# A change to a kernel

A Trainium2 kernel in raw Bass. Each change is traced through the code before it is run; then its result is given, and at the end why.

## The inputs

From the reference program:

~~~python
D_MODEL = 1024
BATCH = 1
SEQ = 256
DEPTH = 1
MEM_LEN = 256
D_MIX = D_MODEL
D_RWKV = D_MIX // 2
D_CONV = D_MIX - D_RWKV
RWKV_HEAD = 64
RWKV_HEADS = D_RWKV // RWKV_HEAD
CONV_WIDTH = 31
DECAY_LORA = 64
AAA_LORA = 64
MV_LORA = 32
GATE_LORA = 128
XA_HEADS = 4
XA_HEAD_DIM = D_MODEL // XA_HEADS
D_FF = -(-8 * D_MODEL // (3 * 256)) * 256
RMS_EPS = 1e-6
LN_EPS = 1e-5
GN_EPS = 64e-5
DECAY_SCALE = math.exp(-0.5)
N_RWKV_COLS = 3 * D_RWKV + DECAY_LORA + AAA_LORA + GATE_LORA
N_IN_FIRST = 2 * D_CONV + N_RWKV_COLS
N_IN_REST = N_IN_FIRST + MV_LORA
DEPTH_2 = 2
N_MIXERS = 2
N_A_LAYERS = (DEPTH_2 + N_MIXERS - 1) // N_MIXERS
N_B_LAYERS = DEPTH_2 // N_MIXERS
ATTN_HEAD_DIM = 128
ATTN_HEADS = D_MODEL // ATTN_HEAD_DIM
MOBA_BLOCK = 256
MOBA_TOPK = 3
Q_CHUNK = 128
ROPE_THETA = 10000.0
SSM_EXPAND = 2
SSM_D_INNER = SSM_EXPAND * D_MODEL
SSM_HEAD_DIM = 64
SSM_HEADS = SSM_D_INNER // SSM_HEAD_DIM
SSM_GROUPS = 8
SSM_HEADS_PER_GROUP = SSM_HEADS // SSM_GROUPS
def setup_inputs(seed=0):
    out = dict(first_inputs(seed))
    for name, value in second_inputs(seed + 1).items():
        if name != "x":
            out[name + "_2"] = value
    return out
def setup_inputs(seed=0):
    import zlib
    import numpy as np
    out = dict(_drawn_inputs(seed))
    spreads = {}
    factors = {'conv_ln_b': 3.551,
     'k_k': 7.281,
     'lnx_b': 4.956,
     'ffn1_norm_2': 3.38,
     'ffn2_norm_2': 3.835,
     'attn_q_norm_2': 8.0,
     'attn_k_norm_2': 8.0,
     'ssm_conv_b_2': 4.496,
     'ssm_norm_2': 8.103}
    for name, (base, spread) in spreads.items():
        noise = np.random.default_rng([zlib.crc32(name.encode()), seed]).standard_normal(out[name].shape)
        drawn = base * np.exp(spread * noise) if base else spread * noise
        out[name] = __import__('jax').numpy.asarray(drawn.astype(out[name].dtype))
    for name, factor in factors.items():
        out[name] = (out[name] * factor).astype(out[name].dtype)
    return out
~~~

## The kernel

This version passes the check below. Parts that the changes do not touch are left out, as marked.

~~~python
import math
from collections import namedtuple
from contextlib import ExitStack
import concourse.bass as bass
from concourse import mybir
F32 = mybir.dt.float32
F32R = mybir.dt.float32r
I32 = mybir.dt.int32
ALU = mybir.AluOpType
ACT = mybir.ActivationFunctionType
AX = mybir.AxisListType
P = 128
T = 256
TT = T // P
D = 1024
KC = D // P
FF = 2816
NB = FF // 256
HD = 64
CK = 64
NCK = T // CK
G = 8
# ... lines 23 to 42 left out
def offsets(table):
    at, out = 0, {}
    for name, width in table:
        out[name] = (at, width)
        at += width
    return out, at
PAT, NP_ = offsets(PCOLS)
RAT, NR_ = offsets(PROWS)
CAT, NC_ = offsets(CCOLS)
def build_program(nc, W, cols, rows, post_gains, consts, x_in, mem_in, pos_in, out):
    with ExitStack() as ctx:
# ... lines 54 to 67 left out
        sg_t = sb("silu_gate", 1024)
        sg = sg_t[:].rearrange("p (q n) -> p q n", q=2)
# ... lines 70 to 81 left out
        PS = ctx.enter_context(nc.psum_tensor("PS", [P, 8, 512], F32))
        def pc(name, i=0, n=1):
            at = PAT[name][0] + i
            return ptab[:, at:at + n]
        def row(name):
            at, w = RAT[name]
            return rtab[:, at:at + w]
        def cn(name, i=0, n=None):
            at, w = CAT[name]
            n = w if n is None else n
            return ctab[:, at + i:at + i + n]
        ident = cn("ident")
# ... lines 94 to 101 left out
        def region(at, words):
            assert at + words <= ARENA, (at, words)
            return arena[:, at:at + words]
        o = 0
        pin_r = region(o, 3598); o += 3598
        pin = pin_r[:, 0:2056].rearrange("p (q c t) -> p q c t", q=4, c=2)
        Pc = pin_r[:, 2056:3096].rearrange("p (s t) -> p s t", s=16)
        bonus = pin_r[:, 0:1024]
        Q_r = region(o, 3584); o += 3584
        Q = Q_r.rearrange("p (c t) -> p c t", c=14)
        r_f, k_f, v_f = Q_r[:, 0:1024], Q_r[:, 1024:2048], Q_r[:, 2048:3072]
        conv = region(o, 1024); o += 1024
        usig = conv
        MEM = region(o, 2048).rearrange("p (t d) -> p t d", t=TT)
        glu = region(o, 1024); o += 1024
        decay = region(o, 1024); o += 1024
        a_f = region(o, 1024); o += 1024
        g_f = region(o, 1024); o += 1024
        kk = region(o, 1024); o += 1024
        V_t = region(o, 1024).rearrange("p (t d) -> p t d", t=TT); o += 1024
        K_t = xn_t[:, 0:1024].rearrange("p (t d) -> p t d", t=TT)
        B_t = xn_t[:, 1024:2048].rearrange("p (t d) -> p t d", t=TT)
        kept = [region(o + 512 * i, 512) for i in range(8)]; o += 8 * 512
        invP = arena[:, o - 4 * 512:o - 2 * 512]
        newton = arena[:, o - 6 * 512:o - 4 * 512]
# ... lines 127 to 134 stand in the diff
        tmp = region(o, 1024); o += 1024
        tmpb = V_t.rearrange("p t d -> p (t d)")
        NLs, Xis = (NL, k_f[:, 0:512]), (Xi, k_f[:, 512:1024])
        Loffs, Qis = (Loff, a_f[:, 0:512]), (Qi, a_f[:, 512:1024])
        YF_r = xn_t[:]
        YF = YF_r.rearrange("p (c t) -> p c t", c=KC)
        qT = region(0, 2048).rearrange("p (c t) -> p c t", c=KC)
        kT2 = region(2048, 2048).rearrange("p (c t) -> p c t", c=KC)
        v2 = region(4096, 2048).rearrange("p (t d) -> p t d", t=TT)
        q_r = region(6144, 2048)
        k_r = region(8192, 2048)
        kmT = region(14336, 2048).rearrange("p (c t) -> p c t", c=KC)
        vm = region(16384, 2048).rearrange("p (t d) -> p t d", t=TT)
        prob = region(10240, 2048).rearrange("p (s m) -> p s m", s=8)
        probT = region(12288, 2048).rearrange("p (h k t) -> p h k t", h=4, k=2)
        rt1 = region(14336, 2048)
        rt2 = region(16384, 2048)
        o = 0
        xsT_r = region(o, 4096); o += 4096
        xsT = xsT_r.rearrange("p (c t) -> p c t", c=16)
        y_s = xsT_r.rearrange("p (t d) -> p t d", t=TT)
        bcT = region(o, 4096).rearrange("p (c t) -> p c t", c=16); o += 4096
        xtok_r = region(o, 4096); o += 4096
        xtok = xtok_r.rearrange("p (t d) -> p t d", t=TT)
        z_r = region(o, 4096); o += 4096
        z_s = z_r.rearrange("p (t d) -> p t d", t=TT)
        Btok = region(o, 1024).rearrange("p (g n) -> p g n", g=G); o += 1024
# ... lines 162 to 164 left out
        xdt = region(o, 512).rearrange("p (q n) -> p q n", q=2); o += 512
        xdec = region(o, 512).rearrange("p (q n) -> p q n", q=2); o += 512
        stT = region(o, 512).rearrange("p (q n) -> p q n", q=2); o += 512
        dx = region(o, 512).rearrange("p (q n) -> p q n", q=2); o += 512
        junk = region(o, 256); o += 256
# ... lines 170 to 174 left out
        nacs, dec0, eacs = sm(64), sm(32), sm(32)
        cvar, cstd, crstd, bst, bag = sm(2), sm(2), sm(2), sm(12), sm(4)
        ymean, ynvar, ynstd, ynrstd = sm(16), sm(16), sm(16), sm(16)
        ysms, ysstd, ysr = sm(16), sm(16), sm(16)
        NAMES = ("half_done hi_ready lo_ready hT_hi g_mult g_hi_ready yf_ready yf_hi o_hi o_ready ysT_hi "
                 "conv1_ready rounded_ready warm_ready x_part y_first g_dx dsplit_hi gain_loaded gain_read "
                 "params_loaded x_loaded mem_loaded pos_loaded out_stored dve_step ssq_ready ms_ready "
                 "std_ready xn_ready xT_ready hT_ready silu_ready act_ready yssq_ready yms_ready ystd_ready "
# ... lines 183 to 189 stand in the diff
                 "invP_ready rk_ready g_sum qk_evac qk_sq qk_ms qk_std qk_roped qkT_done qkT_ready v_ready "
                 "ang_ready trig_ready dt_done dt_abs dt_exp dt_ln aneg dta_ready acs_done acs_ready decay2_done "
                 "conv4_ready xbc_ready z_ready2 sT_done sT_ready g_cb g_lt g_w g_y g_st g_stready g_xdt g_xdec "
                 "g_yev ys_sq ys_ms ys_std ysn_ready ysT_done ysT_ready").split()
        S = namedtuple("Signals", NAMES)(*[sem(n) for n in NAMES])
        loaded = [sem(f"loaded{r}") for r in range(R)]
        def done(eng, name, slot, i=0):
            eng.wait_ge(S.half_done, LOOP * i + 2 * (FIRST[name] + slot) + 2)
        def ffn_half(f, kind, b):
            at = {"G": 3 * b - 1 if b else 0, "U": 3 * b if b else 1, "D": 3 * b + 4 if b < NB - 1 else 32}[kind]
            return 2 * (FIRST[f"ffn{f}"] + at)
# ... lines 201 to 203 left out
        def _(pool):
            tt = nc.gpsimd.tensor_tensor
            c16 = lambda ap: ap.rearrange("p (s t) -> p s t", s=16)
            for k in range(3):
# ... lines 208 to 211 left out
                pool.dma_start(post_gain[:], post_gains[k:k + 1, :].broadcast_to([P, D])).then_inc(S.gain_loaded, 16)
                if k == 0:
                    for n in range(7):
                        if n == 3:
                            pool.wait_ge(S.kkraw_ready, 1)
                            tt(tmp, kk, kk, ALU.mult).then_inc(S.kksq_ready, 1)
# ... lines 218 to 222 left out
                    pool.wait_ge(S.bonus_in, 1)
                    pool.wait_ge(S.scan_done, 1)
                    tt(c16(r_f), c16(r_f), Pc[:, :, 1:65], ALU.mult)
                    pool.wait_ge(S.invP_ready, 1)
                    tt(k_f, k_f, invP, ALU.mult).then_inc(S.rk_ready, 1)
                    pool.wait_ge(S.kk_used, 1)
                    tt(c16(kk), c16(kk), Pc[:, :, 0:64], ALU.mult).then_inc(S.rk_ready, 1)
# ... lines 230 to 236 stand in the diff
            for q, src in enumerate((q_r, k_r)):
                s4 = src.rearrange("p (t h d) -> p t h d", t=TT, h=8)
                w2 = rt2.rearrange("p (t h d) -> p t h d", t=TT, h=8)
                pool.wait_ge(S.qk_normed, q + 1)
                if q:
                    pool.wait_ge(S.qk_roped, q)
                for t in range(TT):
                    sin = tr[:, 0, t, :].unsqueeze(1).broadcast_to([P, 8, 64])
# ... lines 245 to 251 left out
            b4 = lambda ap: ap.unsqueeze(2).broadcast_to([P, 4, 64])
# ... lines 253 to 257 left out
            for n in range(2 * G):
                g, t = n // 2, n % 2
                b = n % 2
                gs = slice(g * 256, (g + 1) * 256)
# ... lines 262 to 295 left out
        def _(pe):
            mm = nc.tensor.matmul
            def norm(k, src=xn):
                pe.wait_ge(S.xn_ready, 4 * k + 2)
                for c in range(KC):
                    if c == 2:
                        pe.wait_ge(S.xn_ready, 4 * k + 4)
                    for t in range(TT):
                        at = c % 2 * 256 + t * P
                        last = nc.tensor.transpose(PS[:, 4 + c // 2, at:at + P], src[:, t, c * P:(c + 1) * P], ident)
                    if c % 2:
                        last.then_inc(S.xT_ready, 1)
            def products(out, lhs, rhs, start, stop):
                mm(out, lhs[0], rhs[0], start=start, stop=False)
                mm(out, lhs[0], rhs[1], start=False, stop=False)
                return mm(out, lhs[1], rhs[0], start=False, stop=stop)
            def feat_half(n, bank, j, i=0, normed=None):
                pe.wait_ge(S.lo_ready, LOOP * i + n + 1)
                for c in range(KC):
                    if normed is not None and c % 2 == 0:
                        pe.wait_ge(S.hT_ready, 8 * normed + c + 2)
                    cs = slice(c * P, (c + 1) * P)
                    last = products(PS[:, bank, j * T:(j + 1) * T], (w_hi[:, n % H, cs], w_lo[:, n % H, cs]),
# ... lines 319 to 323 left out
            def rows_half(n, hi, lo, bank, start, stop, i=0, last_of_x=False):
                pe.wait_ge(S.lo_ready, LOOP * i + n + 1)
                for t in range(TT):
                    ts = slice(t * P, (t + 1) * P)
                    for h in range(2):
                        hs = slice(h * 512, (h + 1) * 512)
# ... lines 330 to 362 left out
            def attention(a, src_q, src_k, src_v, dtiles, first, causal):
                for h in range(4):
                    for t in range(TT):
                        keys = P if causal and t == 0 else T
                        out_ = PS[:, h, t * T:t * T + keys]
                        if causal:
                            mm(PS[:, h, t * T + t * P:t * T + (t + 1) * P], future_r, ident_r, start=True, stop=False)
                            parts = [slice(t * P, (t + 1) * P)] + ([slice(0, P)] if t else [])
                        else:
                            parts = [slice(0, T)]
                        for q, ks in enumerate(parts):
                            for j in range(dtiles):
                                c = (first + h) * dtiles + j
                                last = mm(PS[:, h, t * T + ks.start:t * T + ks.stop], src_q[:, c, t * P:(t + 1) * P],
# ... lines 377 to 379 left out
                def transposed(h):
                    pe.wait_ge(S.prob_ready, 4 * a + h + 1)
                    for m in range(2):
                        for t in range(TT):
                            if causal and m > t:
                                continue
                            at = m * T + t * P
                            last = nc.tensor.transpose(PS[:, 4 + h, at:at + P],
                                                       prob[:, 2 * h + t, m * P:(m + 1) * P], ident)
                    last.then_inc(S.probT_done, 1)
                def output(h):
                    pe.wait_ge(S.probT_ready, 4 * a + h + 1)
                    for j in range(dtiles):
                        c = (first + h) * dtiles + j
                        o_ = h * dtiles + j
                        at = o_ % 2 * T
                        for m in range(2):
                            t0 = m * P if causal else 0
                            last = mm(PS[:, o_ // 2, at + t0:at + T], src_v[:, m, c * P:(c + 1) * P],
# ... lines 399 to 409 left out
            for n in range(11):
# ... lines 411 to 413 left out
                if n == 2:
                    pe.wait_ge(S.lora_ready, 3)
                    for q, rows_ in enumerate((slice(0, 64), slice(64, 128))):
                        for c in range(4):
                            at = PAT["wa_up"][0] + c * P
                            last = mm(PS[:, 4 + 2 * q + c // 2, c % 2 * T:(c % 2 + 1) * T], ptab[rows_, at:at + P],
                                      Q[rows_, 12, :], start=True, stop=True)
                    last.then_inc(S.wa_done, 1)
                if n == 4:
                    pe.wait_ge(S.a_ready, 1)
                    for c in range(4):
                        last = mm(PS[:, 6 + c // 2, c % 2 * T:(c % 2 + 1) * T], pc("g_up", c * P, P), Q[:, 13, :],
# ... lines 426 to 428 left out
                    for c in range(2):
                        last = mm(PS[:, 4 + c, :], cn("pair"), tmp[:, c * 512:(c + 1) * 512], start=True, stop=True)
                    last.then_inc(S.kksum_done, 1)
                if n == 8:
                    pe.wait_ge(S.bonus_in, 1)
                    for c in range(2):
                        last = mm(PS[:, 4 + c, :], cn("pair"), tmpb[:, c * 512:(c + 1) * 512], start=True, stop=True)
# ... lines 436 to 438 left out
            pe.wait_ge(S.rk_ready, 2)
            pe.wait_ge(S.g_ready, 1)
            banks = [0, 1, 2, 3, 6, 7]
            for q, src in enumerate((v_f, k_f, a_f)):
                for t in range(TT):
                    for c in range(4):
                        last = nc.tensor.transpose(PS[:, banks[2 * q + t], c * P:(c + 1) * P],
# ... lines 446 to 451 stand in the diff
                        yield h, ch, h // 2, 64 * (h % 2), 64 * ch, t * P + 64 * ch
            def gram(bank, lhs, rhs, t, at=0):
                for h, ch, c, hp, cp, tok in chunks(t):
                    last = mm(PS[cp:cp + 64, bank + h % 2, at + c * 64:at + (c + 1) * 64],
                              lhs[hp:hp + 64, c * T + tok:c * T + tok + 64],
                              rhs[hp:hp + 64, c * T + tok:c * T + tok + 64], start=True, stop=True)
                return last
            def blockmul(bank, lhs, rhs, t):
                for h, ch, c, hp, cp, tok in chunks(t):
                    last = mm(PS[cp:cp + 64, bank, h * 64:(h + 1) * 64], lhs[cp:cp + 64, h * 64:(h + 1) * 64],
                              rhs[cp:cp + 64, h * 64:(h + 1) * 64], start=True, stop=True)
                return last
            At, Rt, Kt, Bt = kk, r_f, k_f, a_f
            for t in range(TT):
                if t:
                    pe.wait_ge(S.gram_ready, 1)
                gram(0, At, Bt, t)
                gram(0, Bt, At, t, 256)
                gram(2, Kt, At, t)
                gram(2, Kt, Rt, t, 256)
                gram(6, Bt, Rt, t).then_inc(S.gram_done, 1)
            pe.wait_ge(S.gram_ready, 2)
            for lv in range(5):
# ... lines 475 to 480 stand in the diff
                    if lv < 4:
# ... lines 482 to 529 stand in the diff
                    last = nc.tensor.transpose(PS[:, 4 + t, c * P:(c + 1) * P],
                                               conv[:, c * T + t * P:c * T + (t + 1) * P], ident)
            last.then_inc(S.convT_done, 1)
            pe.wait_ge(S.yc_ready, 4)
            pe.wait_ge(S.cn_ready, 2)
            for c in range(4):
                for t in range(TT):
                    at = c % 2 * T + t * P
                    last = nc.tensor.transpose(PS[:, 6 + c // 2, at:at + P], tmp[:, t * 512 + c * P:t * 512 + (c + 1) * P],
                                               ident)
# ... lines 540 to 546 left out
            for c in range(4):
                for t in range(TT):
                    at = c % 2 * T + t * P
                    last = nc.tensor.transpose(PS[:, 4 + c // 2, at:at + P], Y[:, t, c * P:(c + 1) * P], ident)
# ... lines 551 to 580 left out
            for q, src in enumerate((q_r, k_r)):
# ... lines 582 to 587 left out
                for h in range(8):
                    for t in range(TT):
                        at = h % 2 * T + t * P
                        last = nc.tensor.transpose(PS[:, 4 + h // 2, at:at + P], s3[:, t, h * P:(h + 1) * P], ident)
# ... lines 592 to 606 left out
            for t in range(TT):
                for c in range(KC):
                    ts = slice(t * P, (t + 1) * P)
                    mm(PS[:, 4 + t, 0:32], h_hi[:, c, ts].bitcast(F32), pc("w_dt", c * 32, 32), start=c == 0, stop=False)
                    last = mm(PS[:, 4 + t, 0:32], h_lo[:, c, ts].bitcast(F32), pc("w_dt", c * 32, 32), start=False,
# ... lines 612 to 620 left out
            mm(PS[:, 6, 64:96], cn("ones"), dta[:, 0, :], start=True, stop=True).then_inc(S.acs_done, 1)
            pe.wait_ge(S.acs_ready, 1)
            for n in range(16):
                bank = [4, 5, 6, 7][n % 4]
# ... lines 625 to 656 left out
            def back(n):
                g, t, b = n // 2, n % 2, n % 2
                if t == 0:
# ... lines 660 to 662 left out
                    mm(PS[:, 6, 0:256], Btok[:, g, :], xdec[:, g % 2, :], start=True, stop=True).then_inc(S.g_st, 1)
# ... lines 664 to 702 left out
        def _(act):
            A = nc.scalar.activation
            cursor = [0]
            def split(last, i=0):
                while cursor[0] <= min(last, 2 * NSLOTS - 1):
# ... lines 708 to 712 left out
                    A(w_hi[:, n % H, :], raw[:, n % (2 * R), :], ACT.Copy).then_inc(S.hi_ready, 1)
# ... lines 714 to 719 left out
            def stats(k, src=X, parts=0):
                for t in range(TT):
                    for h in range(2):
                        hs = slice(h * 512, (h + 1) * 512)
# ... lines 724 to 770 left out
            def attention(a, scale, causal):
# ... lines 772 to 778 left out
                for h in range(4):
# ... lines 780 to 785 left out
                    for m, t0 in parts:
                        last = A(probT[:, h - 1, m, t0:T], PS[:, 3 + h, m * T + t0:(m + 1) * T], ACT.Copy)
# ... lines 788 to 790 left out
            act.dma_start(rtab[:], rows.broadcast_to([P, NR_])).then_inc(S.rows_loaded, 16)
# ... lines 792 to 801 left out
            for n in range(11):
                when_done("w_in", n)
                if n < 7:
                    if n >= 4:
                        act.wait_ge(S.q_mixed, n - 3)
                    A(pin[:, n % 4, :, 1:T + 1], PS[:, n % 4, :].rearrange("p (c t) -> p c t", c=2), ACT.Copy)\
                        .then_inc(S.pin_ready, 1)
                elif n < 9:
                    A(glu[:, (n - 7) * 512:(n - 6) * 512], PS[:, n % 4, :], ACT.Copy).then_inc(S.pin_ready, 1)
# ... lines 811 to 816 left out
                if n == 2:
                    act.wait_ge(S.q_mixed, 3)
                    for c in range(4):
                        last = A(kk[:, c * T:(c + 1) * T], Q[:, 4 + c, :], ACT.Copy, scale=pc("k_k", c))
                    last.then_inc(S.kkraw_ready, 1)
                    act.wait_ge(S.wa_done, 1)
                    for c in range(4):
                        A(decay[:, c * T:(c + 1) * T], PS[:, 4 + c // 2, c % 2 * T:(c % 2 + 1) * T], ACT.Sigmoid,
                          bias=pc("w0", c))
                    for c in range(4):
                        last = A(a_f[:, c * T:(c + 1) * T], PS[:, 6 + c // 2, c % 2 * T:(c % 2 + 1) * T], ACT.Sigmoid,
# ... lines 828 to 830 left out
                    A(invP, decay, ACT.Exp, scale=DECAY).then_inc(S.decay_ready, 1)
                    act.wait_ge(S.decay_ready, 1)
                    A(decay, decay, ACT.Exp, scale=-DECAY).then_inc(S.decay_ready, 1)
                if n == 4:
                    act.wait_ge(S.g_done, 1)
                    A(g_f, PS[:, 6:8, :].rearrange("p a b -> p (a b)"), ACT.Copy).then_inc(S.g_ready, 1)
                if n == 5:
                    act.wait_ge(S.kkmax_ready, 1)
                    A(tmp, tmp, ACT.Sqrt).then_inc(S.kk_std, 1)
            split(25)
            act.wait_ge(S.tok_done, 1)
            for i, (bank, dst, t) in enumerate(((0, V_t, 0), (1, V_t, 1), (2, K_t, 0), (3, K_t, 1),
# ... lines 843 to 862 stand in the diff
            for c in range(4):
                A(YF[:, c, :], PS[:, 6 + c // 2, c % 2 * T:(c % 2 + 1) * T], ACT.Silu, bias=pc("ln_b", c),
                  scale=pc("ln_g", c)).then_inc(S.convY_ready, 1)
            act.wait_ge(S.convY_ready, 4)
            A(h_hi[:, 0:4, :], YF[:, 0:4, :], ACT.Copy).then_inc(S.yf_hi, 1)
            act.wait_ge(S.ynvar_ready, 1)
            A(ynstd, ynvar, ACT.Sqrt).then_inc(S.ynstd_ready, 1)
            split(2 * FIRST["w_out"] + 5)
            for n in range(2):
                cs = slice(4 + 2 * n, 6 + 2 * n)
                act.wait_ge(S.yT_ready, n + 1)
                A(h_hi[:, cs, :], YF[:, cs, :], ACT.Copy).then_inc(S.yf_hi, 1)
# ... lines 875 to 882 left out
            for n in range(4):
                when_done("km", n)
                A(kmT[:, 2 * n:2 * n + 2, :], PS[:, 4 + n % 2, :].rearrange("p (c t) -> p c t", c=2), ACT.Copy)\
# ... lines 886 to 889 left out
            for b in range(4):
                A(vm[:, b // 2, b % 2 * 512:(b % 2 + 1) * 512], PS[:, b, :], ACT.Copy).then_inc(S.vm_ready, 1)
            to_h(2)
            for n in range(4):
                when_done("wq", n)
                A(qT[:, 2 * n:2 * n + 2, :], PS[:, n, :].rearrange("p (c t) -> p c t", c=2), ACT.Copy)\
                    .then_inc(S.qT_ready, 1)
            attention(0, 1.0 / 16, False)
            def outputs(a, first, banks):
                for n in range(banks):
                    act.wait_ge(S.o_done, [0, 4, 6][a] + n + 1)
                    A(h_hi[:, first + 2 * n:first + 2 * n + 2, :], PS[:, n, :].rearrange("p (c t) -> p c t", c=2),
                      ACT.Copy).then_inc(S.o_hi, 1)
# ... lines 903 to 912 left out
            for q, (dst, bank) in enumerate(((q_r, 0), (k_r, 4))):
                when_done("qk"[q], 3)
                for b in range(4):
                    A(dst[:, b * 512:(b + 1) * 512], PS[:, bank + b, :], ACT.Copy).then_inc(S.qk_evac, 1)
# ... lines 917 to 921 left out
            for b in range(4):
                A(v2[:, b // 2, b % 2 * 512:(b % 2 + 1) * 512], PS[:, b, :], ACT.Copy).then_inc(S.v_ready, 1)
            split(2 * FIRST["attn_o"] + 3)
            for q, dst in enumerate((qT, kT2)):
                act.wait_ge(S.qkT_done, q + 1)
                for n in range(4):
                    A(dst[:, 2 * n:2 * n + 2, :], PS[:, 4 + n, :].rearrange("p (c t) -> p c t", c=2), ACT.Copy)\
                        .then_inc(S.qkT_ready, 1)
            for half in range(2):
                attention(1 + half, 128 ** -0.5, True)
                outputs(1 + half, 4 * half, 2)
# ... lines 933 to 945 left out
            for half in range(2):
                when_done("z", 4 * half + 3)
                for b in range(4):
                    at = half * 1024 + b % 2 * 512
                    A(z_s[:, b // 2, at:at + 512], PS[:, b, :], ACT.Silu).then_inc(S.z_ready2, 1)
# ... lines 951 to 970 left out
            for n in range(10):
# ... lines 972 to 976 left out
                A(dst, PS[:, n % 4, :], ACT.Copy).then_inc(S.sT_ready, 1)
# ... lines 978 to 984 left out
            for n in range(2 * G):
# ... lines 986 to 994 left out
                if t == 0:
# ... lines 996 to 998 left out
                    A(stT[:, g % 2, :], PS[:, 6, 0:256], ACT.Copy).then_inc(S.g_stready, 1)
# ... lines 1000 to 1019 left out
        def _(dve):
# ... lines 1021 to 1037 left out
            def stats(k, src=X, dst=xn):
                dve.wait_ge(S.ssq_ready, 4 * (k + 1))
                step(v.tensor_tensor(ms, ssq[:, 0:4:2], ssq[:, 1:4:2], ALU.add))
                v.tensor_scalar(ms, ms, 1.0 / D, 1e-6, ALU.mult, ALU.add).then_inc(S.ms_ready, 1)
# ... lines 1042 to 1058 left out
            def ynorm(k, bank):
                dve.wait_ge(S.yssq_ready, 4 * (k + 1))
                step(v.tensor_tensor(yms, yssq[:, 0:4:2], yssq[:, 1:4:2], ALU.add))
                v.tensor_scalar(yms, yms, 1.0 / D, 1e-6, ALU.mult, ALU.add).then_inc(S.yms_ready, 1)
# ... lines 1063 to 1070 left out
                for n, (t, hs, b) in enumerate(parts):
# ... lines 1072 to 1075 left out
                    v.tensor_tensor(X[:, t, hs], X[:, t, hs], xn[:, t, hs], ALU.add).then_inc(S.x_part, 1)
                    dve.wait_ge(S.x_part, 4 * k + n + 1)
            residuals = [0]
            def residual(bank, factor, name, slot):
# ... lines 1080 to 1084 left out
                for t in range(TT):
                    if t:
                        done(dve, name, slot)
                    for h in range(2):
                        hs = slice(h * 512, (h + 1) * 512)
                        v.scalar_tensor_tensor(X[:, t, hs], PS[:, bank + 2 * t + h, :], factor, X[:, t, hs],
                                               ALU.mult, ALU.add).then_inc(S.x_part, 1)
# ... lines 1092 to 1154 left out
            v.tensor_copy(upper_r, cn("upper")).then_inc(S.rounded_ready, 1)
            v.memset(pin_r[:, 0:2056].rearrange("p (c t) -> p c t", c=8)[:, :, 0:1], 0.0).then_inc(S.pad_ready, 1)
# ... lines 1157 to 1181 left out
            for c in range(4):
                cs = slice(c * T, (c + 1) * T)
# ... lines 1184 to 1196 left out
            v.scalar_tensor_tensor(invP, newton, 2.0, invP, ALU.add, ALU.mult).then_inc(S.invP_ready, 1)
# ... lines 1198 to 1205 left out
            step(v.tensor_tensor(kk, kk, tmp, ALU.mult))
            shift(6)
            v.scalar_tensor_tensor(a_f, kk, -1.0, a_f, ALU.mult, ALU.mult).then_inc(S.kk_used, 1)
            dve.wait_ge(S.kk_used, 1)
            more()
            v.tensor_tensor(a_f, a_f, invP, ALU.mult).then_inc(S.ab_ready, 1)
            split(25)
            dve.wait_ge(S.bonus_sum_done, 1)
            v.tensor_tensor(bonus, PS[:, 4:6, :].rearrange("p a b -> p (a b)"), v_f, ALU.mult)
            dve.wait_ge(S.tok_done, 1)
            for i, (bank, dst, t) in enumerate(((0, V_t, 0), (1, V_t, 1), (2, K_t, 0), (3, K_t, 1),
                                                (6, B_t, 0), (7, B_t, 1))):
                if i % 2 == 1:
                    v.tensor_copy(dst[:, t, :], PS[:, bank, :]).then_inc(S.tok_ready, 1)
# ... lines 1220 to 1222 left out
            for t in range(TT):
                for s in range(2):
                    last = v.tensor_scalar(tr[:, s, t, :], cn("inv_freq"), posf[:, t:t + 1], None, ALU.mult)
            step(last)
            magic = 12582912.0
            for s in range(2):
                last = v.tensor_scalar(turns[:, s * 128:(s + 1) * 128], trig[:, s * 128:(s + 1) * 128],
                                       1.0 / (2 * math.pi), 0.25 * s, ALU.mult, ALU.add)
            step(last)
            step(v.tensor_scalar(turns, turns, magic, None, ALU.add))
            step(v.tensor_scalar(turns, turns, magic, None, ALU.subtract))
            for part in (6.28125, 0.0019350051879882812, 3.019915981956753e-07):
                step(v.scalar_tensor_tensor(trig, turns, -part, trig, ALU.mult, ALU.add))
            step(v.tensor_scalar(trig[:, 128:256], trig[:, 128:256], math.pi / 2, None, ALU.add))
            v.tensor_scalar(trig, trig, 3.1415925, -3.1415925, ALU.min, ALU.max).then_inc(S.ang_ready, 1)
            h8 = lambda ap: ap.rearrange("p (h t) -> p h t", h=8)
            b8 = lambda m: m.unsqueeze(1).broadcast_to([P, 8, 64])
            taps = [(back, c) for back in range(31) for c in range(4)]
            def tap_steps(n):
                if len(taps) == 124:
                    dve.wait_ge(S.glu_ready, 1)
                for _ in range(min(n, len(taps))):
                    back, c = taps.pop(0)
                    cs = slice(c * T, (c + 1) * T)
                    weight = pc("conv_w", (30 - back) * 4 + c)
                    if back == 0:
                        last_ = v.tensor_scalar(conv[:, cs], glu[:, cs], weight, pc("conv_b", c), ALU.mult, ALU.add)
                    else:
                        late = conv[:, c * T + back:(c + 1) * T]
                        last_ = v.scalar_tensor_tensor(late, glu[:, c * T:(c + 1) * T - back], weight, late,
                                                       ALU.mult, ALU.add)
                    if c == 3 and taps:
                        step(last_)
                    elif not taps:
                        last_.then_inc(S.conv_ready, 1)
            for t in range(TT):
                MT, RKT, RBT, XiT, NL, Xi, Loff = MTs[t], RKTs[t], RBTs[t], XiTs[t], NLs[t], Xis[t], Loffs[t]
                dve.wait_ge(S.gram_done, t + 1)
                grams = lambda bank, at: PS[:, bank:bank + 2, at:at + 256].rearrange("p e (c t) -> p e c t", c=4)
                heads = lambda ap: ap.rearrange("p (c e t) -> p e c t", c=4, e=2)
                m24 = lambda m: m.unsqueeze(1).unsqueeze(1).broadcast_to([P, 2, 4, 64])
                v.tensor_copy(heads(NL), grams(0, 0))
                v.tensor_tensor(heads(XiT), grams(0, 256), m24(cn("off1T")), ALU.mult)
                v.tensor_tensor(heads(MT), grams(2, 0), m24(cn("s_lt_t")), ALU.mult)
                v.tensor_tensor(heads(RKT), grams(2, 256), m24(cn("s_le_t")), ALU.mult)
                v.tensor_tensor(heads(RBT), grams(6, 0), m24(cn("s_le_t")), ALU.mult).then_inc(S.gram_ready, 1)
                dve.wait_ge(S.gram_ready, t + 1)
                v.tensor_tensor(h8(XiT), h8(XiT), b8(cn("eye64")), ALU.add)
                step(v.tensor_tensor(h8(Xi), h8(NL), b8(cn("off", 0, 64)), ALU.mult))
                v.tensor_tensor(h8(Xi), h8(Xi), b8(cn("eye64")), ALU.add)
                v.tensor_tensor(h8(Loff), h8(NL), b8(cn("off", 64, 64)), ALU.mult).then_inc(S.inv_ready, 1)
            for lv in range(5):
                for t in range(TT):
                    XiT, NL, Xi, Loff = XiTs[t], NLs[t], Xis[t], Loffs[t]
                    b = 3 * t
                    dve.wait_ge(S.invx_done, 2 * lv + t + 1)
                    last = v.tensor_tensor(XiT, XiT, PS[:, b + 1, :], ALU.add)
                    if lv < 4:
                        v.tensor_tensor(Xi, Xi, PS[:, b + 2, :], ALU.add)
                        last = v.tensor_tensor(h8(Loff), h8(NL), b8(cn("off", (lv + 2) * 64, 64)), ALU.mult)
                    last.then_inc(S.inv_ready, 1)
                    tap_steps(8)
                    if lv == 0 and t == 0:
# ... lines 1286 to 1298 stand in the diff
                ts, sq = slice(8 * t, 8 * t + 8), sqr[:, t * 512:(t + 1) * 512].rearrange("p (h d) -> p h d", h=8)
                dve.wait_ge(S.yc_ready, 2 * t + 2)
                step(v.tensor_reduce(ymean[:, ts], y8(t), AX.X, ALU.add))
                step(v.tensor_scalar(ymean[:, ts], ymean[:, ts], 1.0 / 64, None, ALU.mult))
                step(v.tensor_tensor(y8(t), y8(t), b8h(ymean, t), ALU.subtract))
                step(v.tensor_tensor(sq, y8(t), y8(t), ALU.mult))
                step(v.tensor_reduce(ynvar[:, ts], sq, AX.X, ALU.add))
# ... lines 1306 to 1313 left out
            v.tensor_scalar(cvar, bag[:, 1:4:2], 1e-5, None, ALU.add).then_inc(S.cvar_ready, 1)
# ... lines 1315 to 1319 left out
            def yf_low(n):
                cs = [slice(0, 4), slice(4, 6), slice(6, 8)][n]
                dve.wait_ge(S.yf_hi, n + 1)
                v.tensor_tensor(h_lo[:, cs, :], YF[:, cs, :], h_hi[:, cs, :].bitcast(F32), ALU.subtract)\
                    .then_inc(S.yf_ready, 1)
            head_stats(1)
            v.tensor_scalar(ynvar, ynvar, 1.0 / 64, 64e-5, ALU.mult, ALU.add).then_inc(S.ynvar_ready, 1)
            yf_low(0)
            dve.wait_ge(S.ynstd_ready, 1)
# ... lines 1329 to 1332 left out
            for n in range(2):
                dve.wait_ge(S.ynT_done, n + 1)
                for c in (2 * n, 2 * n + 1):
                    last = v.scalar_tensor_tensor(YF[:, 4 + c, :], PS[:, 4 + n, c % 2 * T:(c % 2 + 1) * T], pc("lnx_g", c),
                                                  bonus[:, c * T:(c + 1) * T], ALU.mult, ALU.add)
# ... lines 1338 to 1353 left out
            def outputs(a, first, banks):
                for n in range(banks):
                    dve.wait_ge(S.o_hi, [0, 4, 6][a] + n + 1)
                    cs = slice(first + 2 * n, first + 2 * n + 2)
                    v.tensor_tensor(h_lo[:, cs, :], PS[:, n, :].rearrange("p (c t) -> p c t", c=2),
                                    h_hi[:, cs, :].bitcast(F32), ALU.subtract).then_inc(S.o_ready, 1)
# ... lines 1360 to 1373 left out
            for q in range(2):
                when_done("qk"[q], 3)
                dve.wait_ge(S.qk_sq, q + 1)
                qs = slice(q * 16, (q + 1) * 16)
                step(v.tensor_reduce(qkms[:, qs], hd(rt1), AX.X, ALU.add))
                v.tensor_scalar(qkms[:, qs], qkms[:, qs], 1.0 / 128, 1e-6, ALU.mult, ALU.add).then_inc(S.qk_ms, 1)
            for q, (src, gain) in enumerate(((q_r, "q_gain"), (k_r, "k_gain"))):
# ... lines 1381 to 1399 left out
                v.tensor_tensor(hs_(src, 64), hs_(rt1, 64), hs_(rt2, 64), ALU.add).then_inc(S.qk_roped, 1)
# ... lines 1401 to 1428 left out
            v.tensor_tensor(dec0, nacs[:, 0:32], PS[:, 6, 64:96], ALU.add).then_inc(S.acs_ready, 1)
            for c in range(32):
# ... lines 1431 to 1438 left out
                v.scalar_tensor_tensor(dst[:, 3:T], ps[:, 0:T - 3], pc("sconv_w", c), dst[:, 3:T], ALU.mult,
                                       ALU.add).then_inc(S.conv4_ready, 1)
# ... lines 1441 to 1471 left out
            v.tensor_scalar(ysms, ysms, 1.0 / 256, 1e-6, ALU.mult, ALU.add).then_inc(S.ys_ms, 1)
# ... lines 1473 to 1490 left out
def constants():
    import numpy as np
    c = np.zeros((P, NC_), np.float32)
    def put(name, value):
        at, width = CAT[name]
# ... lines 1496 to 1570 left out
~~~

## The check

Each version is built for the chip and then run in the instruction-level simulator with its race detector on. The run must end, and the outputs must be finite and agree with the reference within bounds. A version can fail by a data race, a semaphore race, a deadlock, NaN or inf, wrong values, a read of memory that it has not written, or a refusal by the build. The simulator fills memory that was never written with NaN and refuses most reads of bytes that still belong to an earlier tile.

## Change 1, to the kernel above

~~~diff
--- before.py
+++ after.py
@@ -127,8 +127,12 @@
         MTs, RKTs, RBTs, XiTs = kept[0:2], kept[2:4], kept[4:6], kept[6:8]
         NL, Xi = decay[:, 0:512], decay[:, 512:1024]
         Loff, Qi = sg_t[:, 0:512], sg_t[:, 512:1024]
-        Zn = region(o, 1024).rearrange("p (q c v) -> p q c v", q=2, c=4); o += 1024
-        RU, U = v_f[:, 0:512], v_f[:, 512:1024]
+        two = lambda ap: ap.rearrange("p (t d) -> p t d", t=TT)
+        A_t = two(region(o, 1024)); o += 1024
+        RU0, U0, XA = two(v_f), two(decay), two(sg_t[:])
+        GT = a_f.rearrange("p (g c d) -> p g c d", g=2, c=4)
+        RT = pin_r[:, 1024:2048]
+        Zs = [ap.rearrange("p (c v) -> p c v", c=4) for ap in (kk[:, 0:512], kk[:, 512:1024], Q_r[:, 3072:3584])]
         Y = k_f.rearrange("p (t d) -> p t d", t=TT)
         sqr = a_f
         tshift = kept[0]
@@ -183,7 +187,7 @@
                  "pad_ready pin_ready glu_ready q_mixed lora_ready wa_done g_done decay_ready a_ready g_ready "
                  "kmT_ready vm_ready kkraw_ready kksq_ready kksum_done kkmax_ready bonus_in bonus_sum_done "
                  "ab_ready tok_done tok_ready gram_done gram_ready invq_done invq_ready invx_done inv_ready "
-                 "ru_done ru_ready u_done u_ready z_done z_ready yc_done yc_ready ynvar_ready ynstd_ready "
+                 "at_done at_ready ru_done ru_ready u_done u_ready xa_done xa_ready gt_done gt_ready rt_done rt_ready z_done z_ready yc_done yc_ready ynvar_ready ynstd_ready "
                  "yn_ready ynT_done yT_ready conv_ready convT_done cvar_ready cstd_ready cn_ready cnT_done "
                  "convY_ready score_done nmax_ready exp_ready prob_ready probT_done probT_ready o_done qT_ready "
                  "consts_loaded sin_ready qk_normed kk_std rows_loaded diff_ready kk_used scan_done "
@@ -230,7 +234,7 @@
                     pool.wait_ge(S.pin_ready, 11)
                     tt(glu, glu, usig, ALU.mult).then_inc(S.glu_ready, 1)
                     pool.wait_ge(S.conv_ready, 1)
-                    pool.wait_ge(S.inv_ready, 12)
+                    pool.wait_ge(S.yc_done, 4)
                     pool.dma_start(MEM, mem_in.rearrange("(t p) d -> p t d", p=P)).then_inc(S.mem_loaded, 16)
             tr = trig.rearrange("p (s t f) -> p s t f", s=2, t=TT)
             pool.wait_ge(S.trig_ready, 1)
@@ -446,6 +450,11 @@
                                                    src[:, c * T + t * P:c * T + (t + 1) * P], ident)
             last.then_inc(S.tok_done, 1)
             pe.wait_ge(S.tok_ready, 6)
+            for t in range(TT):
+                for c in range(4):
+                    last = nc.tensor.transpose(PS[:, 4 + t, c * P:(c + 1) * P], kk[:, c * T + t * P:c * T + (t + 1) * P],
+                                               ident)
+            last.then_inc(S.at_done, 1)
             def chunks(t):
                 for h in range(8):
                     for ch in range(2):
@@ -475,6 +484,10 @@
                 for t in range(TT):
                     pe.wait_ge(S.inv_ready, 2 * lv + t + 1)
                     blockmul(3 * t, Loffs[t], XiTs[t], t).then_inc(S.invq_done, 1)
+                if lv == 0:
+                    pe.wait_ge(S.at_ready, 2)
+                    for t in range(TT):
+                        blockmul(6 + t, MTs[t], V_t[:, t, :], t).then_inc(S.ru_done, 1)
                 for t in range(TT):
                     pe.wait_ge(S.invq_ready, 2 * lv + t + 1)
                     last = blockmul(3 * t + 1, Xis[t], Qis[t], t)
@@ -482,48 +495,80 @@
                         last = blockmul(3 * t + 2, Qis[t], Xis[t], t)
                     last.then_inc(S.invx_done, 1)
             pe.wait_ge(S.inv_ready, 12)
-            for g in range(NCK):
+            pairs = [slice(c * P, (c + 1) * P) for c in range(4)]
+            half = lambda g: slice(64 * (g % 2), 64 * (g % 2) + 64)
+            pe.wait_ge(S.ru_ready, 2)
+            for t in range(TT):
+                blockmul(t, XiTs[t], RU0[:, t, :], t).then_inc(S.u_done, 1)
+                blockmul(2 + t, XiTs[t], A_t[:, t, :], t).then_inc(S.xa_done, 1)
+            def state_kv(g):
+                for c, cs in enumerate(pairs):
+                    mm(PS[:, 4 + g, cs], K_t[half(g), g // 2, cs], V_t[half(g), g // 2, cs], start=c == 0, stop=False)
+            def state_bu(g):
+                for c, cs in enumerate(pairs):
+                    last = mm(PS[:, 4 + g, cs], B_t[half(g), g // 2, cs], U0[half(g), g // 2, cs], start=False,
+                              stop=g == 0 and c == 3)
+                if g == 0:
+                    last.then_inc(S.z_done, 1)
+            def state_gz(g):
+                pe.wait_ge(S.z_ready, g)
+                pe.wait_ge(S.gt_ready, g)
+                for c, cs in enumerate(pairs):
+                    last = mm(PS[:, 4 + g, cs], GT[:, g - 1, c, :], Zs[g - 1][:, c, :], start=False, stop=c == 3)
+                last.then_inc(S.z_done, 1)
+            def carry(g, bank):
+                for c, cs in enumerate(pairs):
+                    mm(PS[:, bank, cs], ident, ident, start=True, stop=False)
+                    last = mm(PS[:, bank, cs], XA[half(g), g // 2, cs], B_t[half(g), g // 2, cs], start=False, stop=True)
+                last.then_inc(S.gt_done, 1)
+            def reads(t, bank):
+                for h, ch, c, hp, cp, tok in chunks(t):
+                    at = t * T + c * 64
+                    last = mm(PS[hp:hp + 64, bank + ch, at:at + 64], XA[cp:cp + 64, t, h * 64:(h + 1) * 64],
+                              RBTs[t][cp:cp + 64, h * 64:(h + 1) * 64], start=True, stop=True)
+                return last
+            Y_BANK = [3, 7, 0, 1]
+            def rows_own(g):
                 t, cp = g // 2, 64 * (g % 2)
-                MT, RKT, RBT, XiT = MTs[t], RKTs[t], RBTs[t], XiTs[t]
-                Z = Zn[:, (g - 1) % 2, :, :]
-                tok = t * P + cp
-                if g:
-                    pe.wait_ge(S.z_ready, g)
-                for c in range(4):
-                    if g:
-                        mm(PS[cp:cp + 64, 0, c * P:(c + 1) * P], At[:, c * T + tok:c * T + tok + 64], Z[:, c, :],
-                           start=True, stop=False)
-                    for h in (2 * c, 2 * c + 1):
-                        last = mm(PS[cp:cp + 64, 0, h * 64:(h + 1) * 64], MT[cp:cp + 64, h * 64:(h + 1) * 64],
-                                  V_t[cp:cp + 64, t, h * 64:(h + 1) * 64], start=g == 0, stop=g == 0 or h % 2 == 1)
-                last.then_inc(S.ru_done, 1)
-                pe.wait_ge(S.ru_ready, g + 1)
                 for h in range(8):
-                    last = mm(PS[cp:cp + 64, 1, h * 64:(h + 1) * 64], XiT[cp:cp + 64, h * 64:(h + 1) * 64],
-                              RU[cp:cp + 64, h * 64:(h + 1) * 64], start=True, stop=True)
-                last.then_inc(S.u_done, 1)
-                pe.wait_ge(S.u_ready, g + 1)
-                if g < NCK - 1:
-                    for c in range(4):
-                        cs = slice(c * P, (c + 1) * P)
-                        mm(PS[:, 3, cs], K_t[cp:cp + 64, t, cs], V_t[cp:cp + 64, t, cs], start=True, stop=False)
-                        if g:
-                            mm(PS[:, 3, cs], ident, Z[:, c, :], start=False, stop=False)
-                        last = mm(PS[:, 3, cs], B_t[cp:cp + 64, t, cs], U[cp:cp + 64, cs], start=False, stop=True)
-                    last.then_inc(S.z_done, 1)
-                if g:
-                    pe.wait_ge(S.yc_ready, g)
-                for c in range(4):
-                    if g:
-                        mm(PS[cp:cp + 64, 2, c * P:(c + 1) * P], Rt[:, c * T + tok:c * T + tok + 64], Z[:, c, :],
-                           start=True, stop=False)
-                    for h in (2 * c, 2 * c + 1):
-                        hs = slice(h * 64, (h + 1) * 64)
-                        mm(PS[cp:cp + 64, 2, hs], RKT[cp:cp + 64, hs], V_t[cp:cp + 64, t, hs], start=g == 0,
-                           stop=False)
-                        last = mm(PS[cp:cp + 64, 2, hs], RBT[cp:cp + 64, hs], U[cp:cp + 64, hs], start=False,
-                                  stop=g == 0 or h % 2 == 1)
+                    hs = slice(h * 64, (h + 1) * 64)
+                    mm(PS[cp:cp + 64, Y_BANK[g], hs], RKTs[t][cp:cp + 64, hs], V_t[cp:cp + 64, t, hs], start=h == 0,
+                       stop=False)
+                    last = mm(PS[cp:cp + 64, Y_BANK[g], hs], RBTs[t][cp:cp + 64, hs], U0[cp:cp + 64, t, hs],
+                              start=False, stop=g == 0 and h == 7)
+                if g == 0:
+                    last.then_inc(S.yc_done, 1)
+            def rows_carried(g):
+                t, cp = g // 2, 64 * (g % 2)
+                for c, cs in enumerate(pairs):
+                    last = mm(PS[cp:cp + 64, Y_BANK[g], cs], RT[:, t * 512 + c * P + cp:t * 512 + c * P + cp + 64],
+                              Zs[g - 1][:, c, :], start=False, stop=c == 3)
                 last.then_inc(S.yc_done, 1)
+            for g in range(3):
+                state_kv(g)
+            pe.wait_ge(S.u_ready, 1)
+            state_bu(0)
+            pe.wait_ge(S.xa_ready, 1)
+            carry(1, 7)
+            state_bu(1)
+            pe.wait_ge(S.u_ready, 2)
+            state_bu(2)
+            pe.wait_ge(S.xa_ready, 2)
+            carry(2, 0)
+            reads(0, 1)
+            reads(1, 1).then_inc(S.rt_done, 1)
+            rows_own(0)
+            state_gz(1)
+            rows_own(1)
+            pe.wait_ge(S.rt_ready, 1)
+            rows_carried(1)
+            state_gz(2)
+            rows_own(2)
+            pe.wait_ge(S.rt_ready, 2)
+            rows_own(3)
+            rows_carried(2)
+            pe.wait_ge(S.z_ready, 3)
+            rows_carried(3)
             pe.wait_ge(S.conv_ready, 1)
             for t in range(TT):
                 for c in range(4):
@@ -843,20 +888,26 @@
                                                 (6, B_t, 0), (7, B_t, 1))):
                 if i % 2 == 0:
                     A(dst[:, t, :], PS[:, bank, :], ACT.Copy).then_inc(S.tok_ready, 1)
+            act.wait_ge(S.at_done, 1)
+            for t in range(TT):
+                A(A_t[:, t, :], PS[:, 4 + t, :], ACT.Copy).then_inc(S.at_ready, 1)
             act.wait_ge(S.ang_ready, 1)
             A(trig, trig, ACT.Sin).then_inc(S.trig_ready, 1)
             for lv in range(5):
                 for t in range(TT):
                     act.wait_ge(S.invq_done, 2 * lv + t + 1)
                     A(Qis[t], PS[:, 3 * t, :], ACT.Copy).then_inc(S.invq_ready, 1)
+                if lv == 0:
+                    for t in range(TT):
+                        act.wait_ge(S.ru_done, t + 1)
+                        A(RU0[:, t, :], PS[:, 6 + t, :], ACT.Copy).then_inc(S.ru_ready, 1)
+            for t in range(TT):
+                act.wait_ge(S.u_done, t + 1)
+                A(U0[:, t, :], PS[:, t, :], ACT.Copy).then_inc(S.u_ready, 1)
             for g in range(NCK):
                 t, cp = g // 2, 64 * (g % 2)
-                act.wait_ge(S.ru_done, g + 1)
-                A(RU[cp:cp + 64, :], PS[cp:cp + 64, 0, :], ACT.Copy).then_inc(S.ru_ready, 1)
-                act.wait_ge(S.u_done, g + 1)
-                A(U[cp:cp + 64, :], PS[cp:cp + 64, 1, :], ACT.Copy).then_inc(S.u_ready, 1)
                 act.wait_ge(S.yc_done, g + 1)
-                A(Y[cp:cp + 64, t, :], PS[cp:cp + 64, 2, :], ACT.Copy).then_inc(S.yc_ready, 1)
+                A(Y[cp:cp + 64, t, :], PS[cp:cp + 64, [3, 7, 0, 1][g], :], ACT.Copy).then_inc(S.yc_ready, 1)
             act.wait_ge(S.cvar_ready, 1)
             A(cstd, cvar, ACT.Sqrt).then_inc(S.cstd_ready, 1)
             act.wait_ge(S.cnT_done, 1)
@@ -1286,13 +1337,35 @@
                         for c in range(4):
                             cs = slice(c * T, (c + 1) * T)
                             v.tensor_scalar(bonus[:, cs], bonus[:, cs], pc("lnx_b", c), None, ALU.add)
-            for g in range(NCK - 1):
+            def state(g):
                 dve.wait_ge(S.z_done, g + 1)
                 for c in range(4):
-                    last = v.scalar_tensor_tensor(Zn[:, g % 2, c, :], PS[:, 3, c * P:(c + 1) * P], Pc[:, c * 4 + g, 64:65],
-                                                  cn("pair"), ALU.mult, ALU.mult)
+                    last = v.scalar_tensor_tensor(Zs[g][:, c, :], PS[:, 4 + g, c * P:(c + 1) * P],
+                                                  Pc[:, c * 4 + g, 64:65], cn("pair"), ALU.mult, ALU.mult)
                 last.then_inc(S.z_ready, 1)
-                tap_steps(12 if g < NCK - 2 else len(taps))
+            def carry(g, bank):
+                dve.wait_ge(S.gt_done, g)
+                v.tensor_tensor(GT[:, g - 1, :, :], PS[:, bank, :].rearrange("p (c d) -> p c d", c=4),
+                                cn("pair").unsqueeze(1).broadcast_to([P, 4, P]), ALU.mult).then_inc(S.gt_ready, 1)
+            for t in range(TT):
+                dve.wait_ge(S.xa_done, t + 1)
+                v.tensor_copy(XA[:, t, :], PS[:, 2 + t, :]).then_inc(S.xa_ready, 1)
+            state(0)
+            carry(1, 7)
+            carry(2, 0)
+            dve.wait_ge(S.rt_done, 1)
+            for t in range(TT):
+                for ch in range(2):
+                    part = slice(ch * 64, (ch + 1) * 64)
+                    last = v.tensor_tensor(RT[:, t * 512:(t + 1) * 512].rearrange("p (c t) -> p c t", c=4)[:, :, part],
+                                           PS[:, 1 + ch, t * T:(t + 1) * T].rearrange("p (c t) -> p c t", c=4),
+                                           r_f.rearrange("p (c t) -> p c t", c=4)[:, :, t * P + ch * 64:t * P + ch * 64 + 64],
+                                           ALU.add)
+                last.then_inc(S.rt_ready, 1)
+            state(1)
+            tap_steps(4)
+            state(2)
+            tap_steps(len(taps))
             y8 = lambda t: Y[:, t, :].rearrange("p (h d) -> p h d", h=8)
             b8h = lambda s_, t: s_[:, 8 * t:8 * t + 8].unsqueeze(2).broadcast_to([P, 8, 64])
             def head_stats(t):
~~~

### Trace

1. The hunks in order.
   - Layout: `Zn`, `RU` and `U` go. `A_t` takes the same 1024 words. `RU0` is `v_f`, `U0` is `decay`, `XA` is `sg_t`, `GT` is `a_f`, `RT` is `pin_r[:,1024:2048]`, `Zs` is two `kk` halves and `Q_r[:,3072:3584]`.
   - Names: eight new semaphores.
   - Pool: the MEM load waits for `yc_done` 4 in place of `inv_ready` 12.
   - PE: transposes of `kk` go to banks 4 and 5, `MT*V` at level 0 goes to banks 6 and 7, and the chunk recurrence is rewritten.
   - ACT: evacuates `A_t`, `RU0`, `U0` and Y from banks 3, 7, 0, 1.
   - DVE: new `state`, `carry`, `XA` and `RT` work, with taps re-split.

2. Algebra. The old chunk gives U = Xi(A Z + M V), state W(Z + K'V + B'U) and Y = R Z + RK V + RB U. Here U0 = Xi M V and XA = Xi A, so the state needs (I + B'XA)Z.
   - `carry` forms ident + `XA`^T `B_t`, the transpose wanted as lhsT. It is masked with `pair`, so cross-head blocks vanish, and the identity lies inside the pair blocks.
   - `reads` forms XA^T RBT, which is (RB XA)^T, and DVE adds `r_f`.
   - At g=0 there is no Z term anywhere. The forms agree.

3. `RT` indices. For h=5, ch=1, t=1: c=2, hp=64, cp=64, so the output is partitions 64:128, bank 2, columns 256+128=384:448. DVE reads `PS[:, 2, 256:512]` as c by 64, which puts c=2 at 384. It writes RT at 512+256+64 and adds `r_f` at c*256+128+64. `rows_carried(3)` reads t*512+c*P+cp = 512+256+64. Match.

4. Accumulation flags. `state_kv` starts only at c=0, and its 128 output rows clear all four quadrants of the bank. Columns c=1..3 find clear bits and overwrite, and `state_bu` and `state_gz` then add. Does any start reach banks 4, 5, 6 between? `carry` uses 7 and 0, `reads` 1 and 2, `rows_own` 3, 7, 0, 1. None does. In `rows_own`, h=0 clears only the 64 written rows, RBT adds to the same columns, and h=1 overwrites then adds. `carry` restarts per c, but each pair is finished before the next start, and the Trainium skill's PSUM page says a start clears bits, not data.

5. Could two row tiles meet in one bank and quadrant? In `reads`, the row tile is cp and the bank is `bank + ch`, so one row tile per bank. In `blockmul`, the row tile and output rows are both cp, giving separate quadrants. State banks use half(g) consistently until the K=128 product, which shares those rows. Closed.

6. Early banks. `at` writes 4 and 5 after `tok_ready` 6, whose DVE increments follow the bonus read of 4:6. ACT drains both before `at_ready` 2. PE waits on that before level-0 invx writes bank 4 or 5. Banks 6 and 7 held RBT grams, which DVE read before `gram_ready` 2, and PE waited for it. RU0 is drained by `ru_ready` 2, before banks 6 and 7 are reused.

7. Late banks. After `inv_ready` 12 (2 + 5*2) and the earlier `invq_ready` 10, banks 0 to 5 are free. U0 uses 0 and 1, XA 2 and 3.
   - Bank 7: `carry(1,7)` is read by DVE, and `state_gz(1)` waits `gt_ready` 1 before `rows_own(1)`.
   - Bank 0: `u_ready` 1 precedes `carry(2,0)`, and `gt_ready` 2 precedes `rows_own(2)`.
   - Banks 1 and 2: `u_ready` 2 and `xa_ready` 2 precede `reads`, and `rt_ready` 2 precedes `rows_own(3)` in bank 1.
   - Bank 3: `xa_ready` 2 precedes `rows_own(0)`.
   Each Y bank is written for one chunk only. Conv transposes use 4 and 5 after `conv_ready`, raised after all `state` reads. Banks 6 and 7 are next written after `yc_ready` 4.

8. SBUF overlays.
   - `U0[:,0]` is NLs[0], last read by DVE at level 3. `U0[:,1]` is Xis[0], last read by PE at level 4. ACT writes only after `u_done`, behind `inv_ready` 12.
   - `XA` covers Loffs[0] and Qis[0], whose last PE reads precede `xa_done`.
   - `GT` covers Loffs[1] and Qis[1], same argument through `gt_done`.
   - `RU0` over `v_f`: the DVE bonus read precedes its `tok_ready`, which PE awaited before `ru_done`.
   - `Zs[0]` and `Zs[1]` over `kk`: grams and transposes precede `z_done` on PE. `Zs[2]` covers the LoRA inputs, consumed by PE long before.
   - `RT` sits in dead `pin`, beside `bonus` at 0:1024 and below `Pc` at 2056. The shift readers are partly in left-out lines, but DVE has finished `shift(6)`.

9. Does `sqr = a_f` overwrite `GT` early? `head_stats` follows `state(2)`, which waits `z_done` 3, raised by `state_gz(2)`, the last `GT` reader. Does Y (`k_f`) clobber anything? NLs[1] and Xis[1] are dead after level 4. Both are safe.

10. MEM starts where `glu` starts and covers `decay`, now `U0`. Its last reader is `rows_own(3)`. The fourth `yc_done` is on `rows_carried(3)`, issued later, and the TensorE page says matmuls complete in program order. `glu` is covered by `conv_ready`. This moved wait closes the hazard that `inv_ready` 12 would have left.

11. Waits as a cycle test.
   - PE gives `u_done` 2 and `xa_done` 2 up front.
   - DVE copies XA twice, `state(0)` needs `z_done` 1 from `state_bu(0)`, the carries need `gt_done` 1 and 2, then `rt_done`. PE raises all of these before its first `z_ready` wait.
   - `state_gz(1)` then raises `z_done` 2 and DVE `state(1)` gives `z_ready` 2. `state_gz(2)` gives 3, and `rows_carried(3)` needs `z_ready` 3.
   - ACT at level 0 supplies `invq_ready` 2 before it waits `ru_done`. PE's level-0 `at_ready` was given before ACT's `ang_ready` wait, and DVE raises `ang_ready` unconditionally before the grams. No cycle.
   - Every semaphore has one raising engine in the new code, and `yc_done` rises in chunk order 0,1,2,3.

12. Taps: 80 in the level loop, 4, then 40, total 124. The split at 84 ends on c=3, so `step` still separates rounds. The eight extra names sit on a list of around 160, below the 256 on the core, of which some are reserved. New operands are PSUM with SBUF on DVE, SBUF for matmul inputs, and Copy on ACT, all legal.

13. The riskiest new accesses are the MEM load over `U0`, closed by `yc_done` 4, and the reuse of bank 7 by `rows_own(1)`, closed by `gt_ready` 1. Residual risk lies in left-out users of the removed names or of the reused buffers. The forecast is that the version should pass.

Verdict before the run: it passes the check (chance of passing: 86 in 100).

### Result

The version passed the check.

## Why change 1 passed

A near version failed with a data race:

~~~text
PsumBankConflict: PSUM bank conflict (core 0): PE WRITE(PS) and the earlier PE WRITE(PS) both use PSUM bank 1, partitions 0-31, and nothing orders them: the earlier instruction is PE instruction #1337 and engine PE is only synchronized with PE instructions through #1296. PSUM collision: two Tensor Engine matmuls from different row tiles (stationary operands at SBUF partitions 0 and 64, tiling mode 64x64) write the same PSUM bank quadrant (partitions 0-63 and 0-63) without ordering. The PE array runs different row tiles of one tiling mode concurrently; on trn2 this is NRT error 1004 (PSUM_COLLISION) at 4 or more fp32 columns per matmul and silently wrong sums at 1-2 columns.
[cut]
~~~

From that version to this one (the hunks that bear on the fault; one other is left out):

~~~diff
--- before.py
+++ after.py
@@ -524,7 +524,8 @@
             def reads(t, bank):
                 for h, ch, c, hp, cp, tok in chunks(t):
-                    last = mm(PS[hp:hp + 64, bank, c * P + cp:c * P + cp + 64], XA[cp:cp + 64, t, h * 64:(h + 1) * 64],
+                    at = t * T + c * 64
+                    last = mm(PS[hp:hp + 64, bank + ch, at:at + 64], XA[cp:cp + 64, t, h * 64:(h + 1) * 64],
                               RBTs[t][cp:cp + 64, h * 64:(h + 1) * 64], start=True, stop=True)
-                last.then_inc(S.rt_done, 1)
+                return last
             Y_BANK = [3, 7, 0, 1]
             def rows_own(g):
@@ -556,5 +557,5 @@
             carry(2, 0)
             reads(0, 1)
-            reads(1, 2)
+            reads(1, 1).then_inc(S.rt_done, 1)
             rows_own(0)
             state_gz(1)
@@ -1353,10 +1354,13 @@
             carry(1, 7)
             carry(2, 0)
-            for t in range(TT):
-                dve.wait_ge(S.rt_done, t + 1)
-                v.tensor_tensor(RT[:, t * 512:(t + 1) * 512].rearrange("p (c t) -> p c t", c=4),
-                                PS[:, 1 + t, :].rearrange("p (c t) -> p c t", c=4),
-                                r_f.rearrange("p (c t) -> p c t", c=4)[:, :, t * P:(t + 1) * P],
-                                ALU.add).then_inc(S.rt_ready, 1)
+            dve.wait_ge(S.rt_done, 1)
+            for t in range(TT):
+                for ch in range(2):
+                    part = slice(ch * 64, (ch + 1) * 64)
+                    last = v.tensor_tensor(RT[:, t * 512:(t + 1) * 512].rearrange("p (c t) -> p c t", c=4)[:, :, part],
+                                           PS[:, 1 + ch, t * T:(t + 1) * T].rearrange("p (c t) -> p c t", c=4),
+                                           r_f.rearrange("p (c t) -> p c t", c=4)[:, :, t * P + ch * 64:t * P + ch * 64 + 64],
+                                           ALU.add)
+                last.then_inc(S.rt_ready, 1)
             state(1)
             tap_steps(4)
~~~

The easiest place to break was `reads`. `chunks(t)` gives each matmul an operand start `cp = 64*ch` and output partitions from `hp = 64*(h%2)`, so every output half is written from both row tiles.

In the near version both went to one `bank`. In `reads(0, 1)`, h=0 with ch=0 and ch=1 writes bank 1, partitions 0-63, from operands at partitions 0 and 64, with no wait between. That fits the message: bank 1, operands at 0 and 64, 64x64 tiling. The message does not name source lines, so the exact pair is likely h even, ch 0 against ch 1.

The rule is in the message and the Trainium skill's PSUM page: different row tiles of one tiling mode may not write one bank and quadrant together, and software must order them.

Here `PS[hp:hp + 64, bank + ch, at:at + 64]` gives each row tile its own bank: ch=0 in bank 1, ch=1 in bank 2. Columns `at = t * T + c * 64` put t=0 in 0:256 and t=1 in 256:512. `reads(1, 1).then_inc(S.rt_done, 1)` signals once after both calls, and DVE reads `PS[:, 1 + ch, t * T:(t + 1) * T]`, so the new layout also arrives in the right places. Chip behaviour was not run.

The trace in hindsight. The forecast was right. Step 5 decided it: in `reads`, row tile `cp` and bank `bank + ch` give one row tile per bank. Step 3 supports it; its sample recounts to bank 2, columns 384:448, matched by the DVE read and by `rows_carried(3)`. Step 7 covers reuse: `u_ready` 2 and `xa_ready` 2 before `reads`, `rt_ready` 2 before `rows_own(3)` takes bank 1. One figure is false: step 12 puts the name list at around 160, but the printed list has 142 names before the change and 150 after it. That does not touch the verdict, because the version was built with its list and passed the check.

Step 8 rested partly on left-out shift readers of `pin`; the pass settles that for the simulator. Step 13 named other accesses as riskiest and left out `reads`, where the near version broke.

To carry over. When matmuls contract over 64-partition halves, list operand start partition, output partitions and bank for each unordered pair: different row tiles of one tiling mode need different banks or quadrants, or a wait or an explicit drain between them, and the reader must follow the bank layout.
